# A change to a kernel

A Trainium2 kernel in Tile. Each change is traced through the code before it is run; then its result is given, and at the end why.

## The reference

~~~python
import numpy as np
def setup_inputs():
    batch, seq, dim = 32, 2048, 2048
    return {
        "x": np.random.randn(batch, seq, dim).astype(np.float32),
        "residual": np.random.randn(batch, seq, dim).astype(np.float32),
        "gamma": np.ones(dim, dtype=np.float32),
        "eps": np.float32(1e-6),
    }
def reference(x: np.ndarray, residual: np.ndarray, gamma: np.ndarray,
              eps: float) -> np.ndarray:
    z = x + residual
    rms = np.sqrt(np.mean(z ** 2, axis=-1, keepdims=True) + eps)
    return (z / rms * gamma).astype(np.float32)
import numpy as _np_drawn
_drawn = setup_inputs
def setup_inputs():
    _np_drawn.random.seed(128762925)
    return _drawn()
~~~

## The kernel

This version passes the check below.

~~~python
from contextlib import ExitStack
import concourse.bass as bass
import concourse.tile as tile
from concourse import bass_utils, mybir
from concourse._compat import with_exitstack
@with_exitstack
def kernel_body(
    ctx: ExitStack,
    tc: tile.TileContext,
    x: bass.AP,
    residual: bass.AP,
    gamma: bass.AP,
    eps: float,
    out: bass.AP,
):
    nc = tc.nc
    P = nc.NUM_PARTITIONS
    fp32 = mybir.dt.float32
    Act = mybir.ActivationFunctionType
    mult = mybir.AluOpType.mult
    x_f = x.flatten_outer_dims()
    r_f = residual.flatten_outer_dims()
    o_f = out.flatten_outer_dims()
    n_rows, D = x_f.shape
    R = 7
    STEP = 4
    U = 16
    lead = [3, 5]
    n_full = (n_rows // P - sum(lead)) // R
    sizes = lead + [R] * n_full
    starts = [0]
    for k in sizes:
        starts.append(starts[-1] + P * k)
    assert starts[-1] == n_rows
    n_tiles = len(sizes)
    last = n_tiles - 1
    LO = 3
    n_iter = (last - LO) // 2
    HI = LO + 2 * n_iter
    assert n_iter >= 1
    def rows(t, i):
        k = sizes[i]
        return t[starts[i] : starts[i] + P * k, :].rearrange("(p r) m -> p r m", r=k)
    r_full = r_f[starts[2] :, :].rearrange("(n p r) m -> n p r m", p=P, r=R)
    inv_d = 1.0 / float(D)
    def sb(name, shape):
        return ctx.enter_context(nc.sbuf_tensor(name, shape, fp32))
    def ps(name, shape):
        return ctx.enter_context(nc.psum_tensor(name, shape, fp32))
    sems = []
    def sem(name):
        sems.append(ctx.enter_context(nc.semaphore(name)))
        return sems[-1]
    ctx.enter_context(tc.tile_critical())
    z = [sb(f"z{p}", [P, R, D]) for p in range(2)]
    r_area = sb("r_area", [P, R + STEP, D])
    eps_tile = sb("eps_tile", [P, 1])
    ssq = [[sb(f"ssq{p}{h}", [P, 4]) for h in range(2)] for p in range(2)]
    rms = [[sb(f"rms{p}{h}", [P, 4]) for h in range(2)] for p in range(2)]
    rstd = [[sb(f"rstd{p}{h}", [P, 4]) for h in range(2)] for p in range(2)]
    tail_ssq = sb("tail_ssq", [P, R])
    tail_rms = sb("tail_rms", [P, R])
    tail_rstd = sb("tail_rstd", [P, R])
    sq_junk = ps("sq_junk", [P, D])
    gamma_tile = ps("gamma_tile", [P, D])
    names = ["x_in", "r_in", "s_out", "add_a", "add_b", "rms_a", "rms_b", "done"]
    ev = {k: [sem(f"{k}{p}") for p in range(2)] for k in names}
    x_tail = [sem(f"x_tail{k}") for k in range(4)]
    g_in = sem("g_in")
    dve = sem("dve_own")
    act = sem("act_own")
    s_tail = sem("s_tail")
    tail_ev = {k: sem(f"tail_{k}") for k in ("add", "rms", "done")}
    tail = [(0, 2), (2, 4), (4, 6), (6, 7)]
    def entry(i):
        if i == 0:
            return R + STEP - sizes[0]
        return 0 if i % 2 else STEP
    def parts(i):
        if i == 0:
            return [(0, 2), (2, sizes[0])]
        k = sizes[i] if i < 2 else R
        return [(STEP, k), (0, STEP)] if i % 2 else [(0, R - STEP), (R - STEP, R)]
    class Turn:
        def __init__(self, i, it=None):
            self.i, self.it, self.p = i, it, i % 2
        def at(self, d):
            n = ((self.i + d) // 2 + 1) * U
            return n if self.it is None else self.it * (U // 2) + n
        def wait(self, eng, kind, d=0):
            eng.wait_ge(ev[kind][(self.i + d) % 2], self.at(d))
    def inc(ins, kind, i):
        return ins.then_inc(ev[kind][i % 2], U)
    def load_x(sp, t, d=0):
        i = t.i + d
        inc(sp.dma_start(out=z[i % 2][:, : sizes[i], :], in_=rows(x_f, i)), "x_in", i)
    def load_r(sp, t, d=0):
        i = t.i + d
        e = entry(i)
        inc(
            sp.dma_start(
                out=r_area[:, e : e + sizes[i], :],
                in_=rows(r_f, i) if t.it is None else r_full[t.it + (i - 2)],
            ),
            "r_in",
            i,
        )
    def sp_turn(sp, t):
        i = t.i
        t.wait(sp, "done", -1)
        inc(
            sp.dma_start(out=rows(o_f, i - 1), in_=z[(i - 1) % 2][:, : sizes[i - 1], :]),
            "s_out",
            i - 1,
        )
        if i == last:
            return
        t.wait(sp, "s_out", -1)
        if i + 1 == last:
            for k, (a, b) in enumerate(tail):
                sp.dma_start(
                    out=z[last % 2][:, a:b, :], in_=rows(x_f, last)[:, a:b, :]
                ).then_inc(x_tail[k], U)
        else:
            load_x(sp, t, 1)
    def add(v, i, a, b):
        e = entry(i)
        s = z[i % 2][:, a:b, :]
        return v.tensor_add(out=s, in0=s, in1=r_area[:, e + a : e + b, :])
    def scale(v, i, a, b, rs, c=0):
        for g in range(a, b):
            s = z[i % 2][:, g, :]
            ins = v.scalar_tensor_tensor(
                out=s,
                in0=s,
                scalar=rs[:, c + g - a : c + g - a + 1],
                in1=gamma_tile[:, :],
                op0=mult,
                op1=mult,
            )
        return ins
    def dve_turn(v, t, own):
        i, p = t.i, t.p
        t.wait(v, "x_in")
        t.wait(v, "r_in")
        (a0, b0), (a1, b1) = parts(i)
        inc(add(v, i, a0, b0), "add_a", i)
        inc(add(v, i, a1, b1), "add_b", i)
        for h, (a, b) in enumerate(parts(i)):
            n = b - a
            t.wait(v, "rms_a" if h == 0 else "rms_b")
            v.reciprocal(out=rstd[p][h][:, :n], in_=rms[p][h][:, :n]).then_inc(dve, U)
            v.wait_ge(dve, own(i, h))
            ins = scale(v, i, a, b, rstd[p][h])
        inc(ins, "done", i)
    class Chain:
        def __init__(self, eng, s):
            self.eng, self.s, self.n, self.base = eng, s, 0, None
        def wait(self):
            if self.n:
                self.eng.wait_ge(self.s, self.n if self.base is None else self.base + self.n)
        def next(self, ins):
            ins.then_inc(self.s, 1)
            self.n += 1
    def act_part(s, chain, src, a, b, sq, rm):
        for g in range(a, b):
            if g > a:
                chain.wait()
            chain.next(
                s.activation(
                    out=sq_junk[:, :],
                    in_=src[:, g, :],
                    func=Act.Square,
                    accum_out=sq[:, g - a : g - a + 1],
                )
            )
        chain.wait()
        return s.activation(
            out=rm, in_=sq[:, : b - a], func=Act.Sqrt, bias=eps_tile[:, :], scale=inv_d
        )
    def act_turn(s, t, chain):
        i, p = t.i, t.p
        for h, (a, b) in enumerate(parts(i)):
            chain.wait()
            t.wait(s, "add_a" if h == 0 else "add_b")
            if h == 0 and i > 0:
                load_r(s, t, 1)
            inc(
                act_part(s, chain, z[p], a, b, ssq[p][h], rms[p][h][:, : b - a]),
                "rms_a" if h == 0 else "rms_b",
                i,
            )
    stage = r_area[:, 5:7, :].rearrange("p r m -> p (r m)")
    stage = stage.rearrange("p (a b) -> p a b", a=16)[:, :, : D // 16]
    def sync_program(sp):
        load_x(sp, Turn(0))
        load_r(sp, Turn(0))
        sp.wait_ge(tail_ev["add"], 1)
        for q in range(4):
            sp.dma_start(
                out=stage[32 * q : 32 * q + 1],
                in_=gamma.partition_broadcast(1).rearrange("p (a b) -> p a b", a=16),
            ).then_inc(g_in, U)
        load_r(sp, Turn(1))
        load_x(sp, Turn(1))
        for i in range(1, n_tiles):
            sp_turn(sp, Turn(i))
        for k, (a, b) in enumerate(tail):
            sp.wait_ge(tail_ev["done"], k + 1)
            sp.dma_start(
                out=rows(o_f, last)[:, a:b, :], in_=z[last % 2][:, a:b, :]
            ).then_inc(s_tail, U)
    def vector_program(v):
        v.memset(eps_tile[:, :], float(eps))
        v.memset(stage, 0.0).then_inc(tail_ev["add"], 1)
        v.wait_ge(g_in, 4 * U)
        v.stream_shuffle(gamma_tile[:, :].rearrange("p (a b) -> p a b", a=16), stage, [0] * 32)
        for i in range(LO):
            dve_turn(v, Turn(i), lambda i, h: (2 * i + h + 1) * U)
        with v.Fori(0, 2 * n_iter, 2) as it:
            for i in range(LO, LO + 2):
                dve_turn(v, Turn(i, it), lambda i, h: it * (2 * U) + (2 * i + h + 1) * U)
        for i in range(HI, last):
            dve_turn(v, Turn(i), lambda i, h: (2 * i + h + 1) * U)
        base = 2 * last * U
        t = Turn(last)
        t.wait(v, "r_in")
        def tail_scale(k):
            a, b = tail[k]
            v.wait_ge(tail_ev["rms"], k + 1)
            v.reciprocal(out=tail_rstd[:, a:b], in_=tail_rms[:, a:b]).then_inc(dve, U)
            v.wait_ge(dve, base + (k + 1) * U)
            scale(v, last, a, b, tail_rstd, a).then_inc(tail_ev["done"], 1)
        for k, (a, b) in enumerate(tail):
            v.wait_ge(x_tail[k], U)
            add(v, last, a, b).then_inc(tail_ev["add"], 1)
            if k:
                tail_scale(k - 1)
        tail_scale(len(tail) - 1)
    def scalar_program(s):
        chain = Chain(s, act)
        for i in range(LO):
            act_turn(s, Turn(i), chain)
        with s.Fori(0, 2 * (n_iter - 1), 2) as it:
            n = chain.n
            chain.base = it * R
            for i in range(LO, LO + 2):
                act_turn(s, Turn(i, it), chain)
            assert chain.n - n == 2 * R
        chain.base = None
        chain.n = n + 2 * R * (n_iter - 1)
        for i in range(HI - 2, last):
            act_turn(s, Turn(i), chain)
        for k, (a, b) in enumerate(tail):
            chain.wait()
            s.wait_ge(tail_ev["add"], k + 2)
            act_part(
                s, chain, z[last % 2], a, b, tail_ssq[:, a:b], tail_rms[:, a:b]
            ).then_inc(tail_ev["rms"], 1)
    sync_program(nc.sync)
    vector_program(nc.vector)
    scalar_program(nc.scalar)
    nc.gpsimd.wait_ge(ev["s_out"][(last - 1) % 2], ((last - 1) // 2 + 1) * U)
    nc.gpsimd.wait_ge(s_tail, U * len(tail))
    ids = [a.num for a in sems]
    assert ids == list(range(ids[0], ids[0] + len(ids)))
    nc.gpsimd.sem_clear(range(ids[0], ids[-1] + 1))
_INS = ['x', 'residual', 'gamma', 'eps']
_OUTS = [((32, 2048, 2048), 'float32')]
_NUMBERS = {'eps': 9.999999974752427e-07}
def kernel(**inputs):
    import numpy as _np
    import concourse.bacc as _bacc
    import concourse.tile as _tile
    from concourse import mybir as _mybir
    from concourse.bass_utils import run_bass_kernel_spmd as _run
    nc = _bacc.Bacc("TRN2", target_bir_lowering=False, num_devices=1)
    arrays, args = {}, []
    for name in _INS:
        if name in _NUMBERS:
            args.append(_NUMBERS[name])
            continue
        a = _np.ascontiguousarray(inputs[name])
        if a.dtype.kind in "iu":
            a = a.astype(_np.int64)
        arrays[f"in_{name}_dram"] = a
        args.append(nc.dram_tensor(f"in_{name}_dram", a.shape, _mybir.dt.from_np(a.dtype), kind="ExternalInput").ap())
    for i, (shape, dtype) in enumerate(_OUTS):
        dt = _mybir.dt.from_np(_np.dtype(dtype))
        args.append(nc.dram_tensor(f"out_{i}_dram", shape, dt, kind="ExternalOutput").ap())
    with _tile.TileContext(nc) as tc:
        kernel_body(tc, *args)
    r = _run(nc, [arrays], core_ids=[0])
    got = tuple(r.results[0][f"out_{i}_dram"] for i in range(len(_OUTS)))
    return got[0]
~~~

## The check

Each version is built for the chip and then run in the instruction-level simulator with its race detector on. The run must end, and the outputs must be finite and agree with the reference within bounds. A version can fail by a data race, a semaphore race, a deadlock, NaN or inf, wrong values, a read of memory that it has not written, or a refusal by the build. The simulator fills memory that was never written with NaN and refuses most reads of bytes that still belong to an earlier tile. Tile gives a tile its slot at its first write; tiles of one tag take their slots in the order in which the code first writes them, while other ready work may be reordered; a deadlock over slots is found when the kernel is built.

## Change 1, to the kernel above

~~~diff
--- before.py
+++ after.py
@@ -58,6 +58,7 @@
     ssq = [[sb(f"ssq{p}{h}", [P, 4]) for h in range(2)] for p in range(2)]
     rms = [[sb(f"rms{p}{h}", [P, 4]) for h in range(2)] for p in range(2)]
     rstd = [[sb(f"rstd{p}{h}", [P, 4]) for h in range(2)] for p in range(2)]
+    scratch = sb("scratch", [P, 1024])
     tail_ssq = sb("tail_ssq", [P, R])
     tail_rms = sb("tail_rms", [P, R])
     tail_rstd = sb("tail_rstd", [P, R])
@@ -70,6 +71,7 @@
     dve = sem("dve_own")
     act = sem("act_own")
     s_tail = sem("s_tail")
+    pool = sem("pool_own")
     tail_ev = {k: sem(f"tail_{k}") for k in ("add", "rms", "done")}
     tail = [(0, 2), (2, 4), (4, 6), (6, 7)]
     def entry(i):
@@ -260,6 +262,11 @@
     sync_program(nc.sync)
     vector_program(nc.vector)
     scalar_program(nc.scalar)
+    nc.gpsimd.memset(scratch[:, :], 0.0).then_inc(pool, 1)
+    with nc.gpsimd.Fori(0, 3400, 8) as it:
+        for k in range(8):
+            nc.gpsimd.wait_ge(pool, it + (k + 1))
+            nc.gpsimd.memset(scratch[:, :], 0.0).then_inc(pool, 1)
     nc.gpsimd.wait_ge(ev["s_out"][(last - 1) % 2], ((last - 1) // 2 + 1) * U)
     nc.gpsimd.wait_ge(s_tail, U * len(tail))
     ids = [a.num for a in sems]
~~~

### Trace

1. The diff, hunk by hunk.
- Hunk 1 adds the SBUF tensor `scratch`, `[P, 1024]` fp32, 4096 bytes per partition.
- Hunk 2 adds the semaphore `pool`, allocated between `s_tail` and `tail_ev`.
- Hunk 3 adds to the GpSimd stream one `memset` of `scratch`, then `Fori(0, 3400, 8)` with eight wait-and-memset pairs per trip, all ahead of the final waits and `sem_clear`.

2. SBUF space, in bytes per partition.
- `z`: 2 × 7 × 2048 × 4 = 114688.
- `r_area`: 11 × 2048 × 4 = 90112. Sum 204800.
- `eps_tile` 4, twelve `[P, 4]` tensors 192, three `[P, 7]` tensors 84: 280, giving 205080.
- With `scratch`: 209176.

The Trainium skill, "SBUF — State Buffer", gives 224 KiB active less 16 KiB of DMA scratch, about 208 KiB or 212992 bytes. The margin is 3816 bytes. Padding the sixteen small tensors to 32 or 64 bytes costs under 1 KiB. The exact reserve and alignment of `sbuf_tensor` are not printed. On the printed numbers the tensor fits.

3. Operand legality. `scratch` is in SBUF, fp32, over all 128 partitions, and `memset` is a GpSimd operation. No PSUM operand is involved. Nothing reads `scratch`, so no unwritten read and no path to the output arises from it.

4. Semaphore ids. `sem` appends in call order: 16 + 4 + 4 + 3 = 27 before, 28 now. `pool` comes through the same helper, so it sits inside `range(ids[0], ids[-1] + 1)`. The contiguity assert is unaffected by its position, and `sem_clear` now clears `pool` as well.

5. Are two memsets of `scratch` ever unordered? Memset 0 raises `pool` to 1.
- Trip `it=0`, k=0 waits for `pool >= 1`, then raises it to 2. At k=7 the wait is for 8 and the value becomes 9.
- Trip `it=8`, k=0 waits for 9, which is the completion of the memset just before.
- Trip `it=1696`, k=3 waits for 1700, after 1 + 1696 + 3 = 1700 memsets issued.
- 3400 / 8 = 425 trips. The last is `it=3392`, where k=7 waits for 3400 and its memset raises `pool` to 3401.

Each wait value equals the number of memsets issued so far, with one incrementer and one instruction in flight. Only one increment can meet each wait, and the write-after-write chain is closed by `nc.gpsimd.wait_ge(pool, it + (k + 1))`. The size 3401 compares with `dve`, which reaches 2 × 73 × 16 + 64 = 2400 (512 − 8 = 504 = 72 × 7, so `last` = 73). The Trainium skill does not say how large a semaphore value may be.

6. Can the loop hang? It waits only on `pool`, which the same stream supplies, and no other engine waits on GpSimd. The Trainium skill, "SBUF — State Buffer", describes the port pair shared with VectorE as a lock held for one instruction, where the loser blocks until it ends. That is delay, not a cycle. All DMAs issue from the sync and scalar queues, so descriptor generation on GpSimd plays no part.

7. Is the last increment ordered with the clear? After memset 3401, the GpSimd stream reads:
- `wait_ge(ev["s_out"][0], 37 * U)`, that is 592
- `wait_ge(s_tail, U * len(tail))`, that is 64
- `sem_clear(range(ids[0], ids[-1] + 1))`

The highest wait on `pool` anywhere is 3400. The increment to 3401 fires when the final memset completes, and no line waits for it. The two waits that follow are on DMA stores, which have no dependence on any memset. The Trainium skill, "GPSIMD Engine Reference", states that completion gates only what waits on the instruction's semaphore and does not hold back the next Pool instruction. Program order therefore does not place the increment before the clear. If the stores are already complete when the loop ends, both waits pass at once and the clear can run with the memset in flight, leaving `pool` at 1 afterwards. If the loop ends earlier, only timing separates the two.

8. Do the older semaphores share this gap? The last `dve` increment is waited on in `tail_scale`, the last `act` increment by `chain.wait()` in `act_part`, and both lead through `tail_ev["done"]` to `s_tail`. Odd-parity `s_out` is waited on by `t.wait(sp, "s_out", -1)` ahead of the tail loads. Those increments reach the clear through a chain of waits. `pool`'s last one has no such chain.

9. Weighing. Space fits by about 3.7 KiB on the printed figures, the memsets are ordered among themselves, and the output path is untouched. The fault present on every schedule is the increment of `pool` to 3401, unordered with `sem_clear`. A build refusal for space is possible only through an unprinted reserve. Whether the detector treats the clear as waiting for earlier GpSimd work is not printed. The forecast is a semaphore race at the final clear.

Verdict before the run: it fails with a semaphore race (chance of passing: 36 in 100).

### Result

The version failed with a semaphore race.

~~~text
SemaphoreRace: Pool (I-747) clears semaphore 124:pool_own from 3401 to 0 but is not ordered after these increments of it, which may then land after it:
  Pool (I-742) (incremented it to 3401)
~~~

## Trying a fix

Step 7 found this fault: `Pool (I-742)` is the memset of the last trip, `it=3392` with k=7, whose increment takes `124:pool_own` to 3401, and `Pool (I-747)` is the `sem_clear`. The repair tried here supplies a wait for 3401 on the GpSimd stream ahead of the clear.

~~~diff
--- before.py
+++ after.py
@@ -268,4 +268,5 @@
             nc.gpsimd.wait_ge(pool, it + (k + 1))
             nc.gpsimd.memset(scratch[:, :], 0.0).then_inc(pool, 1)
+    nc.gpsimd.wait_ge(pool, 3401)
     nc.gpsimd.wait_ge(ev["s_out"][(last - 1) % 2], ((last - 1) // 2 + 1) * U)
     nc.gpsimd.wait_ge(s_tail, U * len(tail))
~~~

The message names one increment only, to 3401. The new wait is met when 1 + 425 × 8 = 3401 memsets have finished, so that increment comes before the clear, and the earlier ones are already waited for in the loop. The wait cannot hang, since the same stream issues all 3401 first. It adds no memory and no semaphore. The remaining risk is a second fault that the first one hid, such as wrong output, which nothing in the change suggests. Chance of passing: 95 in 100.

The patched version passed the check.

The run confirms that the wait for 3401 puts the last increment before `sem_clear`, and that no second fault was hidden; the patched version was not run on a chip. The patch cures the fault and keeps all of the change: the tensor, the loop and all 3401 memsets. It gives up only the freedom to clear while the last memset runs. Anywhere between the loop and `sem_clear` would do for the wait.

## Why change 1 failed

The deciding rule, from the message, is that a clear must be ordered after every earlier increment of that semaphore, also where one engine issues both. The passing kernel has the same `sem_clear`, but there GpSimd incremented nothing, and the last `dve` and `act` increments reach the clear through `tail_ev["done"]` and `s_tail`.

On a chip the order is also missing, and a late increment would leave `pool` at 1. The output does not depend on `scratch`, and the run shows nothing of harm to a later run.

The trace in hindsight. Step 7 decided it, and it holds. Step 2 rested on the unprinted reserve and alignment of `sbuf_tensor`; the run reached the simulator, so 209176 bytes fit the build. Step 9's doubt is settled: the detector does not treat the clear as waiting for earlier GpSimd work. Step 5's question on size is settled for the simulator only, where `pool_own` held 3401. The trace named no second fault, and the patched version showed none.

To carry over. When a change adds a semaphore inside a closing `sem_clear` range, or adds increments to one there, check that every increment is ordered before the clear, for example by a wait for the final value or through a chain of other waits. A wait-then-increment loop leaves its last increment unwaited, even on the engine that clears.
